# Recurrent and gated-linear-attention layer with a top-8 mixture of experts

A Trainium2 kernel in raw Bass, and a series of changes to it. Each change is traced through the code, then its result is given.

The kernel runs five engine programs in one block, ordered only by semaphores. The mixing part uses numbered jobs over eight PSUM banks, and weights arrive in pieces that ScalarE and VectorE split into a high and a low part. The router builds tables of expert, live flag and load order in `mods`, and `tables_ready` announces them. In the expert loop each block of 128 slots has its token rows found by a one-hot matmul (`pick` times `pick_cols`), gathered by GpSimd, transposed, multiplied by the expert weights and scatter-added into `sum_dram`. The search and the gather run `AHEAD` = 3 blocks early, ordered by `rel_ready`, `pick_ready`, `idx_psum`, `idx_ready` and `gathered`.

## The inputs

The reference program's inputs, by name, type and shape:

~~~text
x: float32 [1, 512, 1024]
c: float32 [1, 1024]
ada_w: float32 [1, 1024, 6144]
ada_b: float32 [1, 6144]
norm1_g: float32 [1, 1024]
w_in: float32 [1, 1024, 7184]
conv_w: float32 [1, 4, 1024]
conv_b: float32 [1, 1024]
rg_wa: float32 [1, 8, 128, 128]
rg_ba: float32 [1, 1024]
rg_wx: float32 [1, 8, 128, 128]
rg_bx: float32 [1, 1024]
rg_lambda: float32 [1, 1024]
gla_w_up: float32 [1, 16, 512]
gla_b_up: float32 [1, 512]
gla_norm_g: float32 [1, 4, 256]
w_branch_a: float32 [1, 1024, 1024]
w_branch_b: float32 [1, 1024, 1024]
w_out: float32 [1, 1024, 1024]
norm2_g: float32 [1, 1024]
router_w: float32 [1, 1024, 128]
router_b: float32 [1, 128]
exp_w_gu: float32 [1, 128, 1024, 512]
exp_w_down: float32 [1, 128, 256, 1024]
shared_w_gu: float32 [1, 1024, 512]
shared_w_down: float32 [1, 256, 1024]
final_g: float32 [1024]
~~~

## The kernel

This version passes the check below. Parts that the changes do not touch are left out, as marked.

~~~python
from contextlib import ExitStack
import concourse.bass as bass
from concourse import mybir
ALU = mybir.AluOpType
ACT = mybir.ActivationFunctionType
F32 = mybir.dt.float32
F32R = mybir.dt.float32r
BF16 = mybir.dt.bfloat16
U32 = mybir.dt.uint32
AX_X = mybir.AxisListType.X
P = 128
T = 512
TT = T // P
D = 1024
KT = D // P
NC = 512
CHUNK = 64
NCHUNK = T // CHUNK
HEADS = 4
DK = 128
DV = 256
RANK = 16
RNN_BLOCKS = 8
CONV_W = 4
RG_C = 8.0
EPS = 1e-6
E = 128
TOP_K = 8
DE = 256
MOE_BLOCKS = (T * TOP_K - E) // P + E
UNROLL, SPAN = 4, 4
SPANS = -(-MOE_BLOCKS // (UNROLL * SPAN))
AHEAD = 3
TABLE = SPANS * SPAN * UNROLL + 2 * UNROLL
HALVES = 3
ROUTED_SCALE = 2.5
BANKS = 8
W_RX, W_RG, W_Q, W_K, W_V, W_OG, W_LR, W_GA, W_GB = 0, 1024, 2048, 2560, 3072, 4096, 5120, 5136, 6160
ADA_AFTER = {("ya", 0): (4, 5), ("ga", 1): (6, 7), ("ya", 1): (8, 9), ("out", 0): (10, 11)}
PIECES = 4
PK = KT // PIECES
SPLITS = 5
# ... lines 43 to 81 left out
def layer_program(nc, x, c, ada_w, ada_b, norm1_g, w_in, conv_w, conv_b, rg_wa, rg_ba, rg_wx, rg_bx,
                  rg_lambda, gla_w_up, gla_b_up, gla_norm_g, w_branch_a, w_branch_b, w_out, norm2_g,
                  router_w, router_b, exp_w_gu, exp_w_down, shared_w_gu, shared_w_down, final_g, out):
    jobs = plan()
    J = {name: n for n, (name, _) in enumerate(jobs)}
    emptied_by = [engine for _, engine in jobs]
    emptied_n = [emptied_by[:n + 1].count(emptied_by[n]) for n in range(len(jobs))]
    with ExitStack() as ctx:
        def sb(name, shape, dt=F32, where=ctx):
            return where.enter_context(nc.sbuf_tensor(name, shape, dt))
        def sem(name):
            return ctx.enter_context(nc.semaphore(name))
        psum = ctx.enter_context(nc.psum_tensor("psum", [P, BANKS, NC], F32))
        u2_dram = nc.dram_tensor("u2_rows", (T, D), F32, kind="Internal").ap()
        sum_dram = nc.dram_tensor("expert_sum", (T + P, D), F32, kind="Internal").ap()
        x_tok = sb("x_tok", [P, TT, D])
        ident = sb("ident", [P, P])
        ones = sb("ones", [P, P])
        tri = sb("tri", [P, P], BF16)
        ones_b = sb("ones_b", [P, P], BF16)
        iota_row = sb("iota_row", [P, P])
        block_start = sb("block_start", [P, TABLE])
        eps = sb("eps", [P, 1])
        step_word = sb("step_word", [1, 1])
        dummy_row = sb("dummy_row", [P, 1])
        stat = sb("stat", [P, 8])
        rstd = sb("rstd", [P, 8])
        mods = sb("mods", [P, 8, NC])
        g2_row = mods[:, 6:8, :].rearrange("p a b -> p (a b)")
        row_a = sb("row_a", [P, D])
        tmp_tok = sb("tmp_tok", [P, 2, D])
        ring_place = ExitStack()
        ring = sb("ring", [P, 2, KT, NC], F32, ring_place)
        ring_place.close()
        ew_place = ExitStack()
        ew_hi = sb("ew_hi", [P, 2, 2 * HALVES, D], F32R, ew_place)
        ew_place.close()
        mix_floor = ExitStack()
        sb("mix_floor", [P, 2 * KT, NC], F32, mix_floor)
        mix = ExitStack()
        uT_hi = sb("uT_hi", [P, KT, T], F32R, mix)
        uT_lo = sb("uT_lo", [P, KT, T], F32R, mix)
        w_hi = sb("w_hi", [P, SPLITS, PK, NC], F32R, mix)
        w_lo = sb("w_lo", [P, SPLITS, PK, NC], F32R, mix)
        raw_part = ExitStack()
        oT = sb("oT", [P, KT, T], F32, raw_part)
# ... lines 128 to 155 left out
        CW, CB, BA, BX, LAM, GN = 0, 32, 40, 48, 56, 64
# ... lines 157 to 174 left out
        sel = sb("sel", [P, TT, E], F32, moe)
        slot = sb("slot", [P, TT, E], F32, moe)
        hT_place = ExitStack()
        hT_hi = sb("hT_hi", [P, 2, P], F32R, hT_place)
# ... lines 179 to 182 left out
        top8 = sb("top8", [P, TT, TOP_K], F32, moe)
        w3 = sb("w3", [P, TT, E, 3], BF16, moe)
        n_col = sb("n_col", [P, 8], F32, moe)
        nb_rep = sb("nb_rep", [P, P], BF16, moe)
        over = sb("over", [P, TABLE], BF16, moe)
        expert_of = mods[0:1, 2, 0:TABLE].bitcast(U32)
        live_of = mods[0:1, 3, 0:TABLE].bitcast(U32)
        pick = scores[:, 0:2].bitcast(BF16).rearrange("p a (b n) -> p (a b) n", b=2)
        pick_cols = sb("pick_cols", [P, TT, 5], BF16, moe)
        tok_cols = sb("tok_cols", [P, TT, 2], F32, moe)
        got = sb("got", [P, 8], F32, moe)
        rel = sb("rel", [P, TT, 1], F32, moe)
        row_idx = sb("row_idx", [P, UNROLL, 1], U32, moe)
        order_of = mods[0:1, 4, 0:TABLE].bitcast(U32)
# ... lines 197 to 288 left out
        def bank(name):
            return psum[:, J[name] % BANKS, :]
        def wait_job(eng, name):
            eng.wait_ge(job_done, J[name] + 1)
        def wait_emptied(eng, name):
            n = J[name]
            eng.wait_ge(act_emptied if emptied_by[n] == "act" else dve_emptied, emptied_n[n])
        class Own:
            def __init__(self, eng, s):
                self.eng, self.s, self.n = eng, s, 0
            def __call__(self, ins):
                self.n += 1
                ins.then_inc(self.s, 1)
            def settle(self):
                self.eng.wait_ge(self.s, self.n)
# ... lines 304 to 316 left out
        C = {name: n for n, (name, _) in enumerate(chunks)}
        split_names = [name for name, _ in chunks if name[0] != "ada"]
        S = {name: n for n, name in enumerate(split_names)}
        def last_job(name):
            kind, n = name
            return (kind, n, TT - 1) if kind in ("v", "out") else (kind, 4 * n + 3)
        def raw(p):
            return ring[:, 0, PK * p:PK * p + PK]
        def place_of(name, p):
            return (PIECES * S[name] + p) % SPLITS
        def split_hi(act, name):
            for p in range(PIECES):
                act.wait_ge(piece_in[p], 16 * (C[name] + 1))
                before = PIECES * S[name] + p - SPLITS
                if before >= 0:
                    m, q = divmod(before, PIECES)
                    if q < PIECES - 1:
                        act.wait_ge(split_used, (PIECES - 1) * m + q + 1)
                    else:
                        wait_job(act, last_job(split_names[m]))
                act.activation(w_hi[:, place_of(name, p)], raw(p), ACT.Copy).then_inc(hi_ready, 1)
        def split_lo(dve, name):
            for p in range(PIECES):
                at = place_of(name, p)
                dve.wait_ge(hi_ready, PIECES * S[name] + p + 1)
                dve.tensor_tensor(w_lo[:, at], raw(p), w_hi[:, at].bitcast(F32), ALU.subtract).then_inc(pieces_done, 1)
        sgu_w = ring[:, 0]
        sdown_w = ring[:, 1, 0:4].rearrange("p (j a) n -> p j (a n)", j=2)
# ... lines 345 to 348 left out
        def ew_source(e, p):
            one = expert_gu[bass.ds(e, 1), :, 2 * D * p:2 * D * p + 2 * D] if p < 2 else expert_dn[bass.ds(e, 1)]
            return one.rearrange("o p n -> p (o n)")
        def ew_place_of(w, order, p):
            return w[:, bass.ds(order % 2, 1), 2 * p:2 * p + 2].rearrange("p o c n -> p (o c n)")
        def ew_raw_of(p):
            return ew_raw[:, 2 * p:2 * p + 2].rearrange("p c n -> p (c n)")
        def gu_of(w, order, k):
            return w[:, bass.ds(order % 2, 1), k // 2, k % 2 * NC:k % 2 * NC + NC].rearrange("p o n -> p (o n)")
        def dn_of(w, order, j, g):
            return w[:, bass.ds(order % 2, 1), 4 + j, g * NC:g * NC + NC].rearrange("p o n -> p (o n)")
        x_rows = x[0].rearrange("(t p) d -> p t d", p=P)
        SMALL = 5
        GU, HT, IDX, Y0 = 2, 3, 4, 5
        moe_bank = lambda n: psum[:, n, :]
        def live_blocks(eng, ask=True):
            with eng.Fori(0, SPANS) as span:
                live_span = eng.value_load(live_of[0:1, bass.ds(span * (SPAN * UNROLL), 1)], min_val=0, max_val=1)
                with eng.If(live_span > 0):
                    with eng.Fori(0, SPAN) as group:
                        i = span * SPAN + group
                        for s in range(UNROLL):
                            b = i * UNROLL + s
                            if not ask:
                                yield i, s, b
                                continue
                            live = eng.value_load(live_of[0:1, bass.ds(b, 1)], min_val=0, max_val=1)
                            with eng.If(live > 0):
                                yield i, s, b
                    eng.nop()
        block = ctx.enter_context(nc.Block())
        @block.sync
        def _(sp):
            for n, (name, src) in enumerate(chunks):
                for p in range(PIECES):
                    if n:
                        sp.wait_ge(pieces_done, PIECES * (n - 1) + p + 1)
                    sp.dma_start(raw(p), src[:, PK * p:PK * p + PK]).then_inc(piece_in[p], 16)
            sp.wait_ge(pieces_done, PIECES * len(chunks))
            sp.dma_start(sgu_w, k_major(shared_w_gu[0])).then_inc(shared_in[0], 16)
            sp.wait_ge(m_split, KT)
            sp.dma_start(sdown_w, shared_w_down[0].rearrange("(j p) n -> p j n", p=P)).then_inc(shared_in[1], 16)
            wait_job(sp, ("out", 1, TT - 1))
            wait_emptied(sp, ("out", 1, TT - 1))
            sp.wait_ge(tables_ready, 1)
            for i, s, b in live_blocks(sp, ask=False):
                fresh = sp.value_load(fresh_of[0:1, bass.ds(b, 1)], min_val=0, max_val=1)
                with sp.If(fresh > 0):
                    e = sp.value_load(expert_of[0:1, bass.ds(b, 1)], min_val=0, max_val=E - 1)
                    order = sp.value_load(order_of[0:1, bass.ds(b, 1)], min_val=0, max_val=E)
                    for p in range(HALVES):
                        sp.wait_ge(ew_split, order * HALVES + p + 1)
                        sp.dma_start(ew_raw_of(p), ew_source(e, p)).then_inc(ew_in[p], 16)
            sp.wait_ge(experts_done, 1)
            sp.dma_start(sum_tok, sum_dram[0:T].rearrange("(t p) d -> p t d", p=P)).then_inc(sum_in, 16)
            for t in range(TT):
                sp.wait_ge(out_ready, t + 1)
                sp.dma_start(out[0].rearrange("(t p) d -> p t d", p=P)[:, t], x_tok[:, t]).then_inc(stored, 16)
            sp.wait_ge(stored, 16 * TT)
        @block.gpsimd
        def _(pool):
            count = Own(pool, pool_own)
            def own(ins):
                count(ins)
                count.settle()
            own(pool.memset(ident[:], 0.0))
            own(pool.memset(ones[:], 1.0))
            own(pool.memset(ones_b[:], 1.0))
            own(pool.memset(later[:], 1.0))
# ... lines 418 to 425 left out
            own(pool.memset(in_chunk[CHUNK:P, 1:2], 1.0))
            own(pool.iota(iota_row[:], [[1, P]], base=0, channel_multiplier=0, allow_small_or_imprecise_dtypes=True))
            own(pool.iota(block_start[:], [[P, TABLE]], base=0, channel_multiplier=0, allow_small_or_imprecise_dtypes=True))
            own(pool.iota(dummy_row[:], [[0, 1]], base=T + 1, channel_multiplier=1, allow_small_or_imprecise_dtypes=True))
            own(pool.memset(later[CHUNK:P, 0:CHUNK], 0.0))
            pool.nop().then_inc(consts_ready, 1)
            wait_job(pool, ("out", 1, TT - 1))
            pool.memset(xg[:], 0.0).then_inc(xg_zero, 1)
            own(pool.iota(tok_cols[:, :, 0:1], [[0, TT], [0, 1]], base=1, channel_multiplier=1, allow_small_or_imprecise_dtypes=True))
            own(pool.iota(tok_cols[:, :, 1:2], [[P, TT], [0, 1]], base=0, channel_multiplier=0, allow_small_or_imprecise_dtypes=True))
            pool.nop().then_inc(xg_zero, 1)
            for t in range(2):
                pool.wait_ge(u2_out[t % 2], 32)
            pool.wait_ge(sum_started, 16)
            pool.wait_ge(xg_zero, 1)
            for s in range(2):
                pool.dma_start(sum_dram[T:T + P], xg[:, 0]).then_inc(scattered, 16)
                pool.wait_ge(scattered, 16 * s + 16)
            pool.wait_ge(tables_ready, 1)
            def step(n):
                if not isinstance(n, int) or n > 0:
                    pool.wait_ge(step_done, n)
                pool.tensor_tensor(step_word[:], ones[0:1, 0:1], ones[0:1, 0:1], ALU.mult).then_inc(step_done, 1)
            def gather(n, s, at):
                pool.wait_ge(idx_ready, n + 1)
                step(at)
                pool.indirect_dma_start(xg[:, s % 2], None, u2_dram, bass.IndirectOffsetOnAxis(row_idx[:, s], 0),
                                        bounds_check=T - 1, oob_is_err=False).then_inc(gathered[s % 2], 16)
            gather(0, 0, 0)
            gather(1, 1, 1)
            pool.wait_ge(xT_psum, 1)
            gather(2, 2, 2)
            for i, s, b in live_blocks(pool):
                pool.wait_ge(xT_psum, b + 2)
                gather(b + AHEAD, (s + AHEAD) % UNROLL, 2 * b + 3)
                pool.wait_ge(scattered, 16 * b + 32)
                pool.wait_ge(y_ready, b + 2)
                pool.wait_ge(add_ready, b + 1)
                step(2 * b + 4)
                pool.indirect_dma_start(sum_dram, bass.IndirectOffsetOnAxis(add_idx[:, s % 2], 0), y_rows[:, s % 2], None,
                                        compute_op=ALU.add, bounds_check=T + P - 1, oob_is_err=True).then_inc(scattered, 16)
            live_n = pool.value_load(live_count[0:1, 0:1], min_val=1, max_val=MOE_BLOCKS)
            pool.wait_ge(scattered, 16 * live_n + 32)
            pool.wait_ge(step_done, 2 * live_n + 3)
            pool.wait_ge(xT_ready, live_n + 2)
            pool.tensor_tensor(step_word[:], ones[0:1, 0:1], ones[0:1, 0:1], ALU.mult).then_inc(experts_done, 1)
        @block.scalar
        def _(act):
            own = Own(act, act_own)
            act.dma_start(c_col[:], c.rearrange("o (k p) -> p (o k)", p=P), allow_slow_non_contiguous=True).then_inc(c_in, 16)
            act.dma_start(x_first, x_rows).then_inc(x_in, 16)
            act.dma_start(vec_rows[CW:CW + 32, :], conv_w[0].rearrange("j (k p) -> (j k) p", p=P)).then_inc(rows_in, 16)
            for at, v in ((CB, conv_b), (BA, rg_ba), (BX, rg_bx), (LAM, rg_lambda)):
                act.dma_start(vec_rows[at:at + 8, :], v.rearrange("o (k p) -> (o k) p", p=P)).then_inc(rows_in, 16)
            act.dma_start(vec_rows[GN:GN + 8, :], gla_norm_g[0].rearrange("h (k p) -> (h k) p", p=P)).then_inc(rows_in, 16)
            act.dma_start(row_a[:], norm1_g.broadcast_to([P, D])).then_inc(small_in, 16)
            act.dma_start(sh1sc1[:].rearrange("p a n -> p (a n)"), ada_b[:, 0:4 * NC].broadcast_to([P, 4 * NC])).then_inc(small_in, 16)
            act.dma_start(wlr[:], k_major(wl)[:, :, W_LR:W_LR + RANK]).then_inc(small_in, 16)
            act.dma_start(wup[0:RANK, :], gla_w_up[0]).then_inc(small_in, 16)
            act.dma_start(wup[RANK:RANK + 1, :], gla_b_up).then_inc(small_in, 16)
            act.dma_start(gate_w[:, 0], rg_wa[0].rearrange("j p n -> p j n")).then_inc(gates_in, 16)
            act.dma_start(gate_w[:, 1], rg_wx[0].rearrange("j p n -> p j n")).then_inc(gates_in, 16)
            act.wait_ge(c_in, 16)
            act.activation(c_col[:], c_col[:], ACT.Silu).then_inc(c_ready, 1)
            act.wait_ge(x_in, 16)
            for t in range(TT):
# ... lines 492 to 578 left out
            def head_hi(j):
                act.wait_ge(o_raw, j + 1)
                act.activation(o_hi[:, j], (t1, t2)[j % 2], ACT.Copy).then_inc(o_hi_ready, 1)
# ... lines 582 to 593 left out
            for gate, y in (("gb", "yb"), ("ga", "ya")):
                for j in range(KT):
# ... lines 596 to 605 left out
                    if j == 3:
                        if gate == "ga":
                            act.wait_ge(hg_split, KT)
                            act.dma_start(mods[:].rearrange("p a n -> p (a n)"), ada_b[:, 4 * NC:12 * NC].broadcast_to([P, 8 * NC])).then_inc(mods_in, 16)
                        split_hi(act, (gate, 1))
                if gate == "gb":
# ... lines 612 to 622 left out
            split_hi(act, ("out", 1))
            act.dma_start(row_a[:], norm2_g.broadcast_to([P, D])).then_inc(n2_in, 16)
            act.wait_ge(h_res, TT)
            wait_emptied(act, ("ada", 11))
            act.dma_start(router[:], k_major(router_w[0])).then_inc(router_in, 16)
            act.dma_start(bias_row[:], router_b.broadcast_to([P, E])).then_inc(router_in, 16)
            for t in range(TT):
                act.wait_ge(h_res, TT + t + 1)
# ... lines 631 to 639 left out
            for t in range(TT):
                wait_job(act, ("router", t))
                act.activation(scores[:, t], bank(("router", t))[:, 0:E], ACT.Sigmoid).then_inc(act_emptied, 1)
            act.dma_start(row_a[:], final_g.rearrange("(o d) -> o d", o=1).broadcast_to([P, D])).then_inc(fg_in, 16)
            for t in range(TT):
                wait_job(act, ("sgu", t))
# ... lines 646 to 657 left out
            def rows_hi(n, s):
                act.wait_ge(xT_psum, n + 1)
                act.activation(xT_hi[:, s % 2].rearrange("p k n -> p (k n)"), psum[:, 0:2, :].rearrange("p g n -> p (g n)"), ACT.Copy).then_inc(xT_hi_ready, 1)
            def expert_hi(n, pieces):
                fresh = act.value_load(fresh_of[0:1, bass.ds(n, 1)], min_val=0, max_val=1)
                with act.If(fresh > 0):
                    order = act.value_load(order_of[0:1, bass.ds(n, 1)], min_val=0, max_val=E)
                    for p in pieces:
                        act.wait_ge(ew_in[p], order * 16 + 16)
                        act.activation(ew_place_of(ew_hi, order, p), ew_raw_of(p), ACT.Copy).then_inc(ew_hi_ready, 1)
            def silu(n):
                act.wait_ge(gu_done, n + 1)
                if not isinstance(n, int) or n:
                    act.wait_ge(h_ready, n)
                act.activation(gate_h, moe_bank(GU)[:, 0:DE], ACT.Silu).then_inc(silu_done, 1)
# ... lines 673 to 700 left out
        def _(dve):
# ... lines 702 to 719 left out
            def ada_row(i, row):
                wait_job(dve, ("ada", i))
                tt(row, bank(("ada", i)), row, ALU.add).then_inc(dve_emptied, 1)
# ... lines 723 to 733 left out
            def u_lo(t):
                for g in range(2):
                    dve.wait_ge(u_hi, 2 * t + g + 1)
                    at = uT_lo[:, 4 * g:4 * g + 4, t * P:(t + 1) * P]
                    tt(at, bank(("uT", t, g)).rearrange("p (k n) -> p k n", k=4),
                       uT_hi[:, 4 * g:4 * g + 4, t * P:(t + 1) * P].bitcast(F32), ALU.subtract).then_inc(dve_emptied, 1)
            for t in range(TT):
                if t >= 2:
# ... lines 742 to 745 left out
                if t == 0:
                    dve.wait_ge(lr_split, 1)
                    tt(wlr_lo[:], wlr[:], wlr_hi[:].bitcast(F32), ALU.subtract).then_inc(lr_split, 1)
                else:
                    u_lo(t - 1)
# ... lines 751 to 756 left out
            for t in range(TT):
                dve.wait_ge(log_ready, t + 1)
                stt(la[:, t], la[:, t], 0.0, er[:, t], ALU.min, ALU.subtract).then_inc(la_ready, 1)
            dve.wait_ge(sp_ready, 1)
            own(stt(sp4[:, 0:8], vec[:, LAM:LAM + 8], 0.0, sp4[:, 0:8], ALU.min, ALU.subtract))
            own.settle()
            ts(sp4[:, 8:16], sp4[:, 0:8], -RG_C / 2, None, ALU.mult).then_inc(sp_ready, 1)
            split_lo(dve, ("v", 1))
            split_lo(dve, ("k", 0))
# ... lines 766 to 830 left out
            def head_lo(j):
                dve.wait_ge(o_hi_ready, j + 1)
                tt(o_lo[:, j], (t1, t2)[j % 2], o_hi[:, j].bitcast(F32), ALU.subtract).then_inc(o_split, 1)
            for j in range(KT):
                h = j // 2
# ... lines 836 to 860 left out
            for j in range(KT):
                dve.wait_ge(hg_hi, j + 1)
                tt(o_lo[:, j], hgT[:, j], o_hi[:, j].bitcast(F32), ALU.subtract).then_inc(hg_split, 1)
            split_lo(dve, ("ya", 0))
            def merged_lo(j):
                dve.wait_ge(m_hi, j + 1)
                tt(uT_lo[:, j], mT[:, j], uT_hi[:, j].bitcast(F32), ALU.subtract).then_inc(m_split, 1)
            wait_emptied(dve, ("yb", KT - 1))
            for j in range(KT):
# ... lines 870 to 931 left out
            for t in range(TT):
# ... lines 933 to 936 left out
                own.settle()
                own(dve.match_replace(slot[:, t], top8[:, t], sel[:, t], -3e38))
                own.settle()
                own(tt(mask[:, t], slot[:, t], sel[:, t], ALU.not_equal))
                own.settle()
                dve.tensor_copy(mask_b[:, t], mask[:, t]).then_inc(mask_ready, 1)
# ... lines 943 to 947 left out
                own.settle()
                own(ts(w_left[:, t], w_left[:, t], got[:, t:t + 1], ROUTED_SCALE, ALU.mult, ALU.mult))
                own.settle()
            for i in range(3):
                own(dve.tensor_copy(w3[:, :, :, i], w_left[:]))
                own.settle()
                if i < 2:
                    own(tt(w_left[:], w_left[:], w3[:, :, :, i], ALU.subtract))
                    own.settle()
            for t in range(TT):
# ... lines 958 to 962 left out
            wait_emptied(dve, "count")
            own(ts(n_col[:, 4:8], block_start[:, 0:TT], n_col[:, 0:1], None, ALU.is_lt))
            own.settle()
            own(dve.tensor_reduce(n_col[:, 1:2], n_col[:, 4:8], AX_X, ALU.add))
            own.settle()
            ts(nb_rep[:], ones_b[:], n_col[:, 1:2], None, ALU.mult).then_inc(nb_ready, 1)
            wait_job(dve, "pos")
            dve.tensor_copy(slot[:].rearrange("p t e -> p (t e)"), bank("pos")).then_inc(dve_emptied, 1)
            wait_job(dve, "bstart_col")
            tt(n_col[:, 3:4], bank("bstart_col")[:, 0:1], n_col[:, 1:2], ALU.add).then_inc(dve_emptied, 1)
            wait_emptied(dve, "bstart_col")
            own(ts(n_col[:, 3:4], n_col[:, 3:4], float(P), None, ALU.mult))
            own.settle()
            wait_job(dve, "bstart_row")
            ts(sel[:, 0], bank("bstart_row")[:, 0:E], float(P), 1.0, ALU.mult, ALU.add).then_inc(dve_emptied, 1)
            wait_emptied(dve, "bstart_row")
            ts(over[:], block_start[:], n_col[:, 3:4], None, ALU.is_ge).then_inc(over_ready, 1)
            for t in range(TT):
                own(tt(slot[:, t], slot[:, t], sel[:, 0], ALU.add))
            own.settle()
            own(tt(slot[:], slot[:], mask[:], ALU.mult))
            own.settle()
            own(ts(slot[:], slot[:], -1.0, None, ALU.add))
            wait_job(dve, "table")
            own(ts(live_row, bank("table")[0:1, 0:TABLE], float(E), None, ALU.is_lt))
            own.settle()
            own(dve.tensor_reduce(n_col[0:1, 2:3], live_row, AX_X, ALU.add))
            own.settle()
            own(dve.tensor_copy(live_count[:], n_col[0:1, 2:3]))
            own(ts(live_of[0:1, :], bank("table")[0:1, 0:TABLE], float(E), None, ALU.is_lt))
            ts(expert_row[:, 0:TABLE], bank("table")[0:1, 0:TABLE], float(E - 1), None, ALU.min).then_inc(dve_emptied, 1)
            wait_emptied(dve, "table")
            own(dve.tensor_copy(expert_of, expert_row[:, 0:TABLE]))
            own(dve.memset(fresh_row[:, 0:1], 1.0))
            own(tt(fresh_row[:, 1:TABLE], expert_row[:, 1:TABLE], expert_row[:, 0:TABLE - 1], ALU.not_equal))
            own.settle()
            own(tt(fresh_row[:, 0:TABLE], fresh_row[:, 0:TABLE], live_row, ALU.mult))
            own.settle()
            own(dve.tensor_copy(fresh_of, fresh_row[:, 0:TABLE]))
            own.settle()
            own(dve.tensor_tensor_scan(live_row, fresh_row[:, 0:TABLE], fresh_row[:, 0:TABLE], -1.0, ALU.add, ALU.bypass))
            own.settle()
            own(dve.tensor_copy(order_of, live_row))
            dve.wait_ge(xg_zero, 2)
            own(dve.tensor_copy(pick_cols[:, :, 0:2], tok_cols[:]))
            own.settle()
            dve.nop().then_inc(tables_ready, 1)
            def pick_rows(n):
                e = dve.value_load(expert_of[0:1, bass.ds(n, 1)], min_val=0, max_val=E - 1)
                if not isinstance(n, int) or n:
                    dve.wait_ge(idx_psum, n)
                ts(rel[:], slot[:, :, bass.ds(e, 1)], block_start[:, bass.ds(n, 1)], None, ALU.subtract).then_inc(rel_ready, 1)
                dve.tensor_copy(pick_cols[:, :, 2:5], w3[:, :, bass.ds(e, 1), :].rearrange("p t o w -> p t (o w)")).then_inc(pick_ready, 1)
                dve.wait_ge(rel_ready, n + 1)
                tt(pick, iota_row[:].unsqueeze(1).broadcast_to([P, TT, P]), rel[:].broadcast_to([P, TT, P]), ALU.is_equal).then_inc(pick_ready, 1)
            def find_rows(n, s):
                dve.wait_ge(idx_psum, n + 1)
                dve.tensor_copy(got[:, 0:5], moe_bank(IDX)[:, 0:5]).then_inc(found, 1)
                dve.wait_ge(found, 4 * n + 1)
                stt(got[:, 5:6], got[:, 0:1], -1.0, got[:, 1:2], ALU.add, ALU.add).then_inc(found, 1)
                dve.wait_ge(found, 4 * n + 2)
                stt(got[:, 6:7], got[:, 5:6], 0.0, dummy_row[:], ALU.is_lt, ALU.mult).then_inc(found, 1)
                stt(row_w[:, s:s + 1], got[:, 2:3], got[:, 3:4], got[:, 4:5], ALU.add, ALU.add).then_inc(found, 1)
                dve.wait_ge(found, 4 * n + 4)
                tt(row_idx[:, s], got[:, 5:6], got[:, 6:7], ALU.add).then_inc(idx_ready, 1)
            def rows_lo(n, s):
                dve.wait_ge(xT_hi_ready, n + 1)
                tt(xT_lo[:, s % 2].rearrange("p k n -> p (k n)"), psum[:, 0:2, :].rearrange("p g n -> p (g n)"),
                   xT_hi[:, s % 2].rearrange("p k n -> p (k n)").bitcast(F32), ALU.subtract).then_inc(xT_ready, 1)
            def expert_lo(n, pieces):
                fresh = dve.value_load(fresh_of[0:1, bass.ds(n, 1)], min_val=0, max_val=1)
                with dve.If(fresh > 0):
                    order = dve.value_load(order_of[0:1, bass.ds(n, 1)], min_val=0, max_val=E)
                    for p in pieces:
                        dve.wait_ge(ew_hi_ready, order * HALVES + p + 1)
                        tt(ew_place_of(ew_lo, order, p), ew_raw_of(p), ew_place_of(ew_hi, order, p).bitcast(F32), ALU.subtract).then_inc(ew_split, 1)
            def gated_up(n):
                dve.wait_ge(silu_done, n + 1)
                if not isinstance(n, int) or n:
                    dve.wait_ge(hT_psum, n)
                tt(h_tok, gate_h, moe_bank(GU)[:, DE:2 * DE], ALU.mult).then_inc(h_ready, 1)
            dve.nop().then_inc(ew_split, HALVES)
            for n in range(AHEAD):
                pick_rows(n)
                find_rows(n, n)
            pick_rows(AHEAD)
            expert_lo(0, (0, 1))
            rows_lo(0, 0)
            rows_lo(1, 1)
            expert_lo(0, (2,))
            expert_lo(1, (0,))
            gated_up(0)
            expert_lo(1, (1,))
            for i, s, b in live_blocks(dve):
                dve.wait_ge(hT_hi_ready, b + 1)
                tt(hT_lo[:].rearrange("p j n -> p (j n)"), moe_bank(HT)[:, 0:2 * P], hT_hi[:].rearrange("p j n -> p (j n)").bitcast(F32), ALU.subtract).then_inc(hT_ready, 1)
                dve.wait_ge(y_ready, b + 1)
                find_rows(b + AHEAD, (s + AHEAD) % UNROLL)
                dve.wait_ge(scattered, 16 * b + 16)
                dve.tensor_copy(add_idx[:, s % 2], row_idx[:, s]).then_inc(add_ready, 1)
                rows_lo(b + 2, s)
                pick_rows(b + AHEAD + 1)
                expert_lo(b + 1, (2,))
                expert_lo(b + 2, (0,))
                gated_up(b + 1)
                expert_lo(b + 2, (1,))
            dve.wait_ge(sum_in, 16)
            for t in range(TT):
                own2 = tt(sum_tok[:, t], sum_tok[:, t], g2_row, ALU.mult)
                own(own2)
                own.settle()
                tt(x_tok[:, t], x_tok[:, t], sum_tok[:, t], ALU.add).then_inc(h2_res, 1)
            dve.wait_ge(fg_in, 16)
            for t in range(TT):
                dve.wait_ge(roots3, t + 1)
                own(dve.reciprocal(rstd[:, t:t + 1], rstd[:, t:t + 1]))
                own.settle()
                stt(x_tok[:, t], x_tok[:, t], rstd[:, t:t + 1], row_a[:], ALU.mult, ALU.mult).then_inc(out_ready, 1)
        @block.tensor
        def _(pe):
            def start_job(name):
                n = J[name]
                if n >= BANKS:
                    wait_emptied(pe, jobs[n - BANKS][0])
            def end_job(ins):
                ins.then_inc(job_done, 1)
            def product(name, lhs, rhs, dst=None, tiles=KT):
                start_job(name)
                dst = bank(name) if dst is None else dst
                for k in range(tiles):
                    mm = pe.matmul(dst, lhs(k), rhs(k), start=(k == 0), stop=(k == tiles - 1))
                end_job(mm)
            def turn(name, src, tiles):
                start_job(name)
                for i, k in enumerate(tiles):
                    mm = pe.transpose(bank(name)[:, i * P:(i + 1) * P], src(k), ident[:])
                end_job(mm)
# ... lines 1100 to 1115 left out
            def feature_major(name, acts_hi=uT_hi, acts_lo=uT_lo):
                split_jobs(name, [(name[0], j) for j in range(4 * name[1], 4 * name[1] + 4)], acts_hi, acts_lo, False)
            def token_major(name, names, acts_hi=uT_hi, acts_lo=uT_lo):
                split_jobs(name, names, acts_hi, acts_lo, True)
            def ada_product(i, acc):
                start_job(("ada", i))
                pe.wait_ge(pieces_done, PIECES * C[("ada", i)] + PIECES)
                end_job(pe.matmul(bank(("ada", i)), ones[:], acc, start=True, stop=True))
            pe.wait_ge(consts_ready, 1)
            pe.wait_ge(rows_in, 16 * 6)
# ... lines 1126 to 1175 left out
            for n in range(2):
                feature_major(("rx", n))
                if n == 0:
                    for h in range(HEADS):
                        pe.wait_ge(sq_ready, h + 1)
                        product(("ss", h), lambda k: ones[:], lambda k: tmpT[:, 2 * (h % 2) + k], tiles=2)
                    pe.wait_ge(gates_in, 32)
                for j in range(4 * n, 4 * n + 4):
# ... lines 1184 to 1214 left out
            pe.wait_ge(mask_ready, TT)
            product("count", lambda t: mask_b[:, t], lambda t: ones_b[:, 0:1], dst=bank("count")[:, 0:1], tiles=TT)
            start_job("pos")
            for t in range(TT):
                for i in range(t + 1):
                    mm = pe.matmul(bank("pos")[:, t * E:(t + 1) * E], tri[:] if i == t else ones_b[:], mask_b[:, i], start=(i == 0), stop=(i == t))
            end_job(mm)
            pe.wait_ge(nb_ready, 1)
            product("bstart_col", lambda k: tri[:], lambda k: nb_rep[:, 0:1], dst=bank("bstart_col")[:, 0:1], tiles=1)
            product("bstart_row", lambda k: nb_rep[:], lambda k: tri[:], dst=bank("bstart_row")[:, 0:E], tiles=1)
            pe.wait_ge(over_ready, 1)
            product("table", lambda k: ones_b[:, 0:1], lambda k: over[:], dst=bank("table")[0:1, 0:TABLE], tiles=1)
            for t in range(TT):
                wait_emptied(pe, ("sgu", t))
                turn(("shT", t), lambda k: sh_tok[:, t, k * P:(k + 1) * P], range(2))
            pe.wait_ge(shared_in[1], 16)
            wait_emptied(pe, ("shT", TT - 1))
            for n in range(2):
                for t in range(TT):
                    product(("sdown", n, t), lambda k: shT[:, k, t * P:(t + 1) * P], lambda k: sdown_w[:, k, n * NC:(n + 1) * NC], tiles=2)
            def find(n):
                pe.wait_ge(pick_ready, 2 * n + 2)
                if not isinstance(n, int) or n:
                    pe.wait_ge(idx_ready, n)
                for t in range(TT):
                    mm = pe.matmul(moe_bank(IDX)[:, 0:5], pick[:, t], pick_cols[:, t], start=(t == 0), stop=(t == TT - 1))
                mm.then_inc(idx_psum, 1)
            def turn_rows(n, s, uses):
                pe.wait_ge(gathered[s % 2], uses)
                if not isinstance(n, int) or n:
                    pe.wait_ge(xT_ready, n)
                for k in range(KT):
                    mm = pe.transpose(moe_bank(k // 4)[:, (k % 4) * P:(k % 4 + 1) * P], xg[:, s % 2, bass.ds(k, P, KT)], ident[:])
                mm.then_inc(xT_psum, 1)
            def gate_up(n, s, order):
                pe.wait_ge(xT_ready, n + 1)
                pe.wait_ge(ew_split, order * HALVES + HALVES + 2)
                for k in range(KT):
                    for m, (w, rows) in enumerate(((ew_hi, xT_hi), (ew_lo, xT_hi), (ew_hi, xT_lo))):
                        mm = pe.matmul(moe_bank(GU), rows[:, s % 2, k], gu_of(w, order, k),
                                       start=(k == 0 and m == 0), stop=(k == KT - 1 and m == 2))
                mm.then_inc(gu_done, 1)
            pe.wait_ge(act_emptied, emptied_by.count("act"))
            pe.wait_ge(dve_emptied, emptied_by.count("dve"))
            pe.wait_ge(tables_ready, 1)
            for n in range(AHEAD):
                find(n)
            turn_rows(0, 0, 16)
            turn_rows(1, 1, 16)
            first = pe.value_load(order_of[0:1, 0:1], min_val=0, max_val=E)
            gate_up(0, 0, first)
            for i, s, b in live_blocks(pe):
                order = pe.value_load(order_of[0:1, bass.ds(b, 1)], min_val=0, max_val=E)
                after = pe.value_load(order_of[0:1, bass.ds(b + 1, 1)], min_val=0, max_val=E)
                pe.wait_ge(h_ready, b + 1)
                for j in range(2):
                    mm = pe.transpose(moe_bank(HT)[:, j * P:(j + 1) * P], h_tok[:, bass.ds(j, P, 2)], ident[:])
                mm.then_inc(hT_psum, 1)
                find(b + AHEAD)
                turn_rows(b + 2, s, 16 * (2 * i + (s + 2) // 2) + 16)
                gate_up(b + 1, s + 1, after)
# ... lines 1276 to 1284 left out
_INS = ["x", "c", "ada_w", "ada_b", "norm1_g", "w_in", "conv_w", "conv_b", "rg_wa", "rg_ba", "rg_wx", "rg_bx",
        "rg_lambda", "gla_w_up", "gla_b_up", "gla_norm_g", "w_branch_a", "w_branch_b", "w_out", "norm2_g",
        "router_w", "router_b", "exp_w_gu", "exp_w_down", "shared_w_gu", "shared_w_down", "final_g"]
def kernel(**inputs):
# ... lines 1289 to 1294 left out
    for name in _INS:
        a = _np.ascontiguousarray(inputs[name])
        arrays[f"in_{name}"] = a
        args.append(nc.dram_tensor(f"in_{name}", a.shape, _mybir.dt.from_np(a.dtype), kind="ExternalInput").ap())
    result = nc.dram_tensor("result", (1, T, D), _mybir.dt.float32, kind="ExternalOutput").ap()
# ... lines 1300 to 1303 left out
~~~

## The check

Each version is built for the chip and then run in the instruction-level simulator with its race detector on. The run must end, and the outputs must be finite and agree with the reference within bounds. A version can fail by a data race (a PSUM bank conflict among them), a semaphore race, a deadlock, NaN or inf, wrong values, a read of memory that it has not written, or a refusal by the build. The simulator fills memory that was never written with NaN and refuses most reads of bytes that still belong to an earlier tile.

## Change 1, to the kernel above

~~~diff
--- before.py
+++ after.py
@@ -451,13 +451,29 @@
                 step(at)
                 pool.indirect_dma_start(xg[:, s % 2], None, u2_dram, bass.IndirectOffsetOnAxis(row_idx[:, s], 0),
                                         bounds_check=T - 1, oob_is_err=False).then_inc(gathered[s % 2], 16)
+            def pick_rows(n):
+                e = pool.value_load(expert_of[0:1, bass.ds(n, 1)], min_val=0, max_val=E - 1)
+                if not isinstance(n, int) or n:
+                    pool.wait_ge(idx_psum, n)
+                pool.tensor_tensor(rel[:], slot[:, :, bass.ds(e, 1)], block_start[:, bass.ds(n, 1)].unsqueeze(1).broadcast_to([P, TT, 1]), ALU.subtract).then_inc(rel_ready, 1)
+                pool.tensor_copy(pick_cols[:, :, 2:5], w3[:, :, bass.ds(e, 1), :].rearrange("p t o w -> p t (o w)")).then_inc(pick_ready, 1)
+                pool.wait_ge(rel_ready, n + 1)
+                pool.tensor_tensor(step_word[:], ones[0:1, 0:1], ones[0:1, 0:1], ALU.mult)
+                for t in range(TT):
+                    own_loop = pool.tensor_scalar(pick[:, t], iota_row[:], rel[:, t], None, ALU.is_equal)
+                    own_loop.then_inc(pick_ready, 1)
+            pick_rows(0)
+            pick_rows(1)
             gather(0, 0, 0)
+            pick_rows(2)
             gather(1, 1, 1)
+            pick_rows(AHEAD)
             pool.wait_ge(xT_psum, 1)
             gather(2, 2, 2)
             for i, s, b in live_blocks(pool):
                 pool.wait_ge(xT_psum, b + 2)
                 gather(b + AHEAD, (s + AHEAD) % UNROLL, 2 * b + 3)
+                pick_rows(b + AHEAD + 1)
                 pool.wait_ge(scattered, 16 * b + 32)
                 pool.wait_ge(y_ready, b + 2)
                 pool.wait_ge(add_ready, b + 1)
@@ -1007,14 +1023,6 @@
             own(dve.tensor_copy(pick_cols[:, :, 0:2], tok_cols[:]))
             own.settle()
             dve.nop().then_inc(tables_ready, 1)
-            def pick_rows(n):
-                e = dve.value_load(expert_of[0:1, bass.ds(n, 1)], min_val=0, max_val=E - 1)
-                if not isinstance(n, int) or n:
-                    dve.wait_ge(idx_psum, n)
-                ts(rel[:], slot[:, :, bass.ds(e, 1)], block_start[:, bass.ds(n, 1)], None, ALU.subtract).then_inc(rel_ready, 1)
-                dve.tensor_copy(pick_cols[:, :, 2:5], w3[:, :, bass.ds(e, 1), :].rearrange("p t o w -> p t (o w)")).then_inc(pick_ready, 1)
-                dve.wait_ge(rel_ready, n + 1)
-                tt(pick, iota_row[:].unsqueeze(1).broadcast_to([P, TT, P]), rel[:].broadcast_to([P, TT, P]), ALU.is_equal).then_inc(pick_ready, 1)
             def find_rows(n, s):
                 dve.wait_ge(idx_psum, n + 1)
                 dve.tensor_copy(got[:, 0:5], moe_bank(IDX)[:, 0:5]).then_inc(found, 1)
@@ -1043,9 +1051,7 @@
                 tt(h_tok, gate_h, moe_bank(GU)[:, DE:2 * DE], ALU.mult).then_inc(h_ready, 1)
             dve.nop().then_inc(ew_split, HALVES)
             for n in range(AHEAD):
-                pick_rows(n)
                 find_rows(n, n)
-            pick_rows(AHEAD)
             expert_lo(0, (0, 1))
             rows_lo(0, 0)
             rows_lo(1, 1)
@@ -1061,7 +1067,6 @@
                 dve.wait_ge(scattered, 16 * b + 16)
                 dve.tensor_copy(add_idx[:, s % 2], row_idx[:, s]).then_inc(add_ready, 1)
                 rows_lo(b + 2, s)
-                pick_rows(b + AHEAD + 1)
                 expert_lo(b + 1, (2,))
                 expert_lo(b + 2, (0,))
                 gated_up(b + 1)
@@ -1233,7 +1238,7 @@
                 for t in range(TT):
                     product(("sdown", n, t), lambda k: shT[:, k, t * P:(t + 1) * P], lambda k: sdown_w[:, k, n * NC:(n + 1) * NC], tiles=2)
             def find(n):
-                pe.wait_ge(pick_ready, 2 * n + 2)
+                pe.wait_ge(pick_ready, 5 * n + 5)
                 if not isinstance(n, int) or n:
                     pe.wait_ge(idx_ready, n)
                 for t in range(TT):
~~~

The change moves `pick_rows` from the Vector engine to GpSimd, splits the compare into one instruction per `t`, adds an uncounted write of `step_word` before it, and makes `find` wait for `5 * n + 5`. Two things are to be checked: whether every write of `step_word` is ordered against the writes in `step`, and whether five increments of `pick_ready` per block cover all that `find` reads.

`step` writes `step_word` and adds one to `step_done`, and a later `step(n)` waits for `n` of those. The new line in `pick_rows` writes `step_word` and increments nothing. GpSimd's order is `pick_rows(0)`, `pick_rows(1)`, `gather(0, 0, 0)`. In that gather, `idx_ready` at 1 comes from `find_rows(0)`, which follows `find(0)`, which waited for five `pick_ready`: block 0 only. Of block 1, `pool.wait_ge(rel_ready, n + 1)` covers the `rel` write and nothing behind it. `step(0)` skips its wait, so its write of `step_word` is unordered against the one in `pick_rows(1)`.

The `pick_ready` count holds. One copy into `pick_cols` and four slices of `pick` make five, and `pick_rows(n + 1)` first waits for `idx_psum`, so no increment of the next block enters `5 * n + 5`.

Both racing writes store the same product of ones, on partition 0 of one Q7 core that runs in order, so a chip would be left with the same bytes; the check's rule is what breaks.

Verdict: it fails with a data race.

Result: the version failed with a data race.

~~~text
RaceCondition: Single-core race (core 0)
WRITE(step_word) without proper synchronization with prior op WRITE(step_word) which is Pool instruction #37, but this WRITE is only synchronized with Pool instructions through #35.
Prior Instruction I-769 :  PL TensorTensor wait:S[rel_ready]>=2 out=[dt.float32@step_word_set:[[1, 1], [1, 1]]] in=[dt.float32@ones_set:[[128, 1], [1, 1]], dt.float32@ones_set:[[128, 1], [1, 1]]] op=AluOpType.mult 
Current Instruction I-775 :  PL TensorTensor wait:S[idx_ready]>=1 out=[dt.float32@step_word_set:[[1, 1], [1, 1]]] in=[dt.float32@ones_set:[[128, 1], [1, 1]], dt.float32@ones_set:[[128, 1], [1, 1]]] op=AluOpType.mult  update:S[step_done]++1
~~~

## Change 2, to the kernel above

~~~diff
--- before.py
+++ after.py
@@ -451,13 +451,29 @@
                 step(at)
                 pool.indirect_dma_start(xg[:, s % 2], None, u2_dram, bass.IndirectOffsetOnAxis(row_idx[:, s], 0),
                                         bounds_check=T - 1, oob_is_err=False).then_inc(gathered[s % 2], 16)
+            def pick_rows(n):
+                e = pool.value_load(expert_of[0:1, bass.ds(n, 1)], min_val=0, max_val=E - 1)
+                if not isinstance(n, int) or n:
+                    pool.wait_ge(idx_psum, n)
+                pool.tensor_tensor(rel[:], slot[:, :, bass.ds(e, 1)], block_start[:, bass.ds(n, 1)].unsqueeze(1).broadcast_to([P, TT, 1]), ALU.subtract).then_inc(rel_ready, 1)
+                pool.tensor_copy(pick_cols[:, :, 2:5], w3[:, :, bass.ds(e, 1), :].rearrange("p t o w -> p t (o w)")).then_inc(pick_ready, 1)
+                pool.wait_ge(rel_ready, n + 1)
+                pool.tensor_tensor(step_word[:], ones[0:1, 0:1], ones[0:1, 0:1], ALU.mult)
+                for t in range(TT):
+                    own_loop = pool.tensor_scalar(pick[:, t], iota_row[:], rel[:, t], None, ALU.is_equal)
+                    own_loop.then_inc(pick_ready, 1)
+            pick_rows(0)
+            pick_rows(1)
             gather(0, 0, 0)
+            pick_rows(2)
             gather(1, 1, 1)
+            pick_rows(AHEAD)
             pool.wait_ge(xT_psum, 1)
             gather(2, 2, 2)
             for i, s, b in live_blocks(pool):
                 pool.wait_ge(xT_psum, b + 2)
                 gather(b + AHEAD, (s + AHEAD) % UNROLL, 2 * b + 3)
+                pick_rows(b + AHEAD + 1)
                 pool.wait_ge(scattered, 16 * b + 32)
                 pool.wait_ge(y_ready, b + 2)
                 pool.wait_ge(add_ready, b + 1)
@@ -1233,7 +1249,7 @@
                 for t in range(TT):
                     product(("sdown", n, t), lambda k: shT[:, k, t * P:(t + 1) * P], lambda k: sdown_w[:, k, n * NC:(n + 1) * NC], tiles=2)
             def find(n):
-                pe.wait_ge(pick_ready, 2 * n + 2)
+                pe.wait_ge(pick_ready, 5 * n + 5)
                 if not isinstance(n, int) or n:
                     pe.wait_ge(idx_ready, n)
                 for t in range(TT):
~~~

The change adds a `pick_rows` on GpSimd with its calls, leaves the Vector engine's `pick_rows` and its calls in place, and makes `find` wait for `5 * n + 5`. Two things are to be checked: whether `rel`, `pick_cols` and `pick` have ordered writers for each block, and whether the counts of `rel_ready` and `pick_ready` reach their thresholds only when that block's data is complete.

`tables_ready` is the last signal between the two engines before both reach block 0. The Vector engine raises it with a `nop` and goes on to its own `pick_rows(0)`; GpSimd passes `pool.wait_ge(tables_ready, 1)` and enters its `pick_rows(0)`. For n = 0, `if not isinstance(n, int) or n:` skips the `idx_psum` wait on both. The Vector engine writes `rel` and then reads it in the `ALU.is_equal` compare into `pick`. GpSimd's `ALU.subtract` writes the same `rel`, and no wait places that write behind the compare's read. This is a data race on `rel`.

The counts mix as well. `rel_ready` gains two per block, so block 0 alone meets the 2 that block 1 asks for. `pick_ready` gains 2 + 5 = 7 per block against 5, so `find(1)`, at ten, can be released by three of block 1's seven, such as GpSimd's copy and two slices.

The uncounted `step_word` write in `pick_rows(1)` is also unordered against `step(0)`, but it stands later on GpSimd's queue than the first `rel` write.

Verdict: it fails with a data race.

Result: the version failed with a data race.

~~~text
RaceCondition: Single-core race (core 0)
WRITE(rel) without proper synchronization with prior op READ(rel) which is DVE instruction #531, but this WRITE is only synchronized with DVE instructions through #528.
Prior Instruction I-4115 : DVE TensorTensor wait:S[rel_ready]>=1 out=[dt.bfloat16@scores_set:[[1024, 128], [1, 512]]] in=[dt.float32@iota_row_set:[[128, 128], [0, 4], [1, 128]], dt.float32@rel_set:[[4, 128], [1, 4], [0, 128]]] op=AluOpType.is_equal  update:S[pick_ready]++1
Current Instruction I-728 :  PL TensorTensor out=[dt.float32@rel_set:[[4, 128], [1, 4]]] in=[dt.float32@slot_set:R[Pool_tmp_731][[512, 128], [128, 4]], dt.float32@block_start_set:[[168, 128], [0, 4], [1, 1]]] op=AluOpType.subtract  update:S[rel_ready]++1
~~~

## Change 3, to the kernel above

~~~diff
--- before.py
+++ after.py
@@ -103,6 +103,7 @@
         block_start = sb("block_start", [P, TABLE])
         eps = sb("eps", [P, 1])
         step_word = sb("step_word", [1, 1])
+        pick_word = sb("pick_word", [1, 1])
         dummy_row = sb("dummy_row", [P, 1])
         stat = sb("stat", [P, 8])
         rstd = sb("rstd", [P, 8])
@@ -451,13 +452,29 @@
                 step(at)
                 pool.indirect_dma_start(xg[:, s % 2], None, u2_dram, bass.IndirectOffsetOnAxis(row_idx[:, s], 0),
                                         bounds_check=T - 1, oob_is_err=False).then_inc(gathered[s % 2], 16)
+            def pick_rows(n):
+                e = pool.value_load(expert_of[0:1, bass.ds(n, 1)], min_val=0, max_val=E - 1)
+                if not isinstance(n, int) or n:
+                    pool.wait_ge(idx_psum, n)
+                pool.tensor_tensor(rel[:], slot[:, :, bass.ds(e, 1)], block_start[:, bass.ds(n, 1)].unsqueeze(1).broadcast_to([P, TT, 1]), ALU.subtract).then_inc(rel_ready, 1)
+                pool.tensor_copy(pick_cols[:, :, 2:5], w3[:, :, bass.ds(e, 1), :].rearrange("p t o w -> p t (o w)")).then_inc(pick_ready, 1)
+                pool.wait_ge(rel_ready, n + 1)
+                pool.tensor_tensor(pick_word[:], ones[0:1, 0:1], ones[0:1, 0:1], ALU.mult)
+                for t in range(TT):
+                    own_loop = pool.tensor_scalar(pick[:, t], iota_row[:], rel[:, t], None, ALU.is_equal)
+                    own_loop.then_inc(pick_ready, 1)
+            pick_rows(0)
+            pick_rows(1)
             gather(0, 0, 0)
+            pick_rows(2)
             gather(1, 1, 1)
+            pick_rows(AHEAD)
             pool.wait_ge(xT_psum, 1)
             gather(2, 2, 2)
             for i, s, b in live_blocks(pool):
                 pool.wait_ge(xT_psum, b + 2)
                 gather(b + AHEAD, (s + AHEAD) % UNROLL, 2 * b + 3)
+                pick_rows(b + AHEAD + 1)
                 pool.wait_ge(scattered, 16 * b + 32)
                 pool.wait_ge(y_ready, b + 2)
                 pool.wait_ge(add_ready, b + 1)
@@ -1043,9 +1060,7 @@
                 tt(h_tok, gate_h, moe_bank(GU)[:, DE:2 * DE], ALU.mult).then_inc(h_ready, 1)
             dve.nop().then_inc(ew_split, HALVES)
             for n in range(AHEAD):
-                pick_rows(n)
                 find_rows(n, n)
-            pick_rows(AHEAD)
             expert_lo(0, (0, 1))
             rows_lo(0, 0)
             rows_lo(1, 1)
@@ -1061,7 +1076,6 @@
                 dve.wait_ge(scattered, 16 * b + 16)
                 dve.tensor_copy(add_idx[:, s % 2], row_idx[:, s]).then_inc(add_ready, 1)
                 rows_lo(b + 2, s)
-                pick_rows(b + AHEAD + 1)
                 expert_lo(b + 1, (2,))
                 expert_lo(b + 2, (0,))
                 gated_up(b + 1)
@@ -1233,7 +1247,7 @@
                 for t in range(TT):
                     product(("sdown", n, t), lambda k: shT[:, k, t * P:(t + 1) * P], lambda k: sdown_w[:, k, n * NC:(n + 1) * NC], tiles=2)
             def find(n):
-                pe.wait_ge(pick_ready, 2 * n + 2)
+                pe.wait_ge(pick_ready, 5 * n + 5)
                 if not isinstance(n, int) or n:
                     pe.wait_ge(idx_ready, n)
                 for t in range(TT):
~~~

The change issues `pick_rows` from GpSimd with a new scratch tile `pick_word`, drops the Vector engine's calls but not its definition, and makes `find` wait for `5 * n + 5`. Two things are to be checked: whether the waits among `gather`, `pick_rows`, `find` and `find_rows` can all be met in the new order, and whether repeated writes of `pick_word` and `rel` are ordered.

`pick_rows(0)` has no `idx_psum` wait, and its five increments release `find(0)`. `idx_psum` at 1 then releases `find_rows(0)`, which raises `idx_ready`, and `pick_rows(1)`. `find(1)` needs ten and `idx_ready` at 1, `find(2)` fifteen and 2; none of these needs a gather beyond its place in the queue, so both early gathers and `pick_rows(AHEAD)` get their counts. In the loop, `gather(b + AHEAD, ...)` waits for `idx_ready` at b + 4, hence for `find(b + 3)` and for `pick_rows(b + 3)`, the latter issued before this trip. `idx_psum` is then already b + 4, which is all that `pick_rows(b + AHEAD + 1)` asks. No circle forms.

`pick_rows(n + 1)` starts behind `idx_psum` at n + 1, which `find(n)` raises after `5 * n + 5`, so the four slices reading `rel` for block n are complete, and so are the matmuls reading `pick` and `pick_cols`. `pick_word` precedes those slices on partition 0. By the Trainium skill's GPSIMD Engine Reference a core finishes its share of one instruction before starting the next, so completed slices imply a completed `pick_word`.

Verdict: it passes the check.

Result: the version passed the check.

## Change 4, on top of change 3

This one passes the check and is taken as given; later changes start from it.

~~~diff
--- before.py
+++ after.py
@@ -1024,14 +1024,6 @@
             own(dve.tensor_copy(pick_cols[:, :, 0:2], tok_cols[:]))
             own.settle()
             dve.nop().then_inc(tables_ready, 1)
-            def pick_rows(n):
-                e = dve.value_load(expert_of[0:1, bass.ds(n, 1)], min_val=0, max_val=E - 1)
-                if not isinstance(n, int) or n:
-                    dve.wait_ge(idx_psum, n)
-                ts(rel[:], slot[:, :, bass.ds(e, 1)], block_start[:, bass.ds(n, 1)], None, ALU.subtract).then_inc(rel_ready, 1)
-                dve.tensor_copy(pick_cols[:, :, 2:5], w3[:, :, bass.ds(e, 1), :].rearrange("p t o w -> p t (o w)")).then_inc(pick_ready, 1)
-                dve.wait_ge(rel_ready, n + 1)
-                tt(pick, iota_row[:].unsqueeze(1).broadcast_to([P, TT, P]), rel[:].broadcast_to([P, TT, P]), ALU.is_equal).then_inc(pick_ready, 1)
             def find_rows(n, s):
                 dve.wait_ge(idx_psum, n + 1)
                 dve.tensor_copy(got[:, 0:5], moe_bank(IDX)[:, 0:5]).then_inc(found, 1)
~~~

## Change 5, on top of change 4

~~~diff
--- before.py
+++ after.py
@@ -1239,7 +1239,7 @@
                 for t in range(TT):
                     product(("sdown", n, t), lambda k: shT[:, k, t * P:(t + 1) * P], lambda k: sdown_w[:, k, n * NC:(n + 1) * NC], tiles=2)
             def find(n):
-                pe.wait_ge(pick_ready, 5 * n + 5)
+                pe.wait_ge(pick_ready, 2 * n + 2)
                 if not isinstance(n, int) or n:
                     pe.wait_ge(idx_ready, n)
                 for t in range(TT):
~~~

The change lowers the `pick_ready` count that `find` waits for from `5 * n + 5` to `2 * n + 2`, with GpSimd's `pick_rows` left as it is. Two things are to be checked: whether `pick_cols` and all four slices of `pick` for block `n` are written before the matmuls read them, and whether `idx_psum` keeps the next `pick_rows` from overwriting what `find` still reads.

GpSimd's `pick_rows` increments `pick_ready` once at the copy into `pick_cols` and then once per slice in `for t in range(TT):`. At `2 * n + 2`, `find(0)` is released by two: the copy and slice 0. Its four matmuls read `pick[:, 0]` to `pick[:, 3]` with no wait between them, so slices 1 to 3 are read unordered against their writes. Those bytes are `scores[:, 0:2].bitcast(BF16)`, where `ACT.Sigmoid` left fp32 values. Seen as bf16, every second element is the low half of a float, arbitrary mantissa bits, and a pattern with all exponent bits set is NaN or inf. These NaN elements are in the stationary operand of the sum in `moe_bank(IDX)`.

`idx_psum` does hold `pick_rows(1)` until the last matmul of `find(0)`, since matmuls finish in program order. But `find(1)` asks for only four, which block 0's five already supply, plus `idx_ready` at 1, so it can read `pick` and `pick_cols` while `pick_rows(1)` writes them. Block 0 is searched first, so its stale slices bring the NaN first.

Verdict: it produces NaN or inf.

Result: the version produced NaN or inf.

~~~text
NonfiniteError: scores has 300 nan elements, 1.8310546875%
~~~
